# A change to a kernel

A Trainium2 kernel in Tile. Each change is traced through the code before it is run; then its result is given, and at the end why.

## The inputs

From the reference program:

~~~python
D_MODEL = 1024
BATCH = 1
SEQ = 512
DEPTH = 2
CHUNK = 64
N_EVEN = (DEPTH + 1) // 2
N_ODD = DEPTH // 2
D_FF = 2816
DEEPNORM_ALPHA = (2 * DEPTH) ** 0.25
DEEPNORM_BETA = (8 * DEPTH) ** -0.25
LN_EPS = 1e-5
NEG_INF = -1e30
ATT_HEAD_DIM = 64
ATT_WIDTH = 3 * D_MODEL // 4
ATT_HEADS = ATT_WIDTH // ATT_HEAD_DIM
N_PREV_CHUNKS = 8
N_BAND = N_PREV_CHUNKS + 1
REL_CLIP = 128
SSM_WIDTH = D_MODEL - ATT_WIDTH
SSM_GROUP = 16
SSM_GROUPS = SSM_WIDTH // SSM_GROUP
SSM_STATE = 64
DT_MIN = 1e-3
DT_MAX = 1e-1
POOL_WINDOWS = (2, 4, 8, 16)
POOL_WIDTH = D_MODEL // 2
POOL_GROUP = POOL_WIDTH // len(POOL_WINDOWS)
SGU_WIDTH = D_MODEL - POOL_WIDTH
SGU_CHUNK = 128
SGU_HEADS = 4
SGU_HEAD_DIM = SGU_WIDTH // SGU_HEADS
AB_IN = 3 * ATT_WIDTH + SSM_WIDTH
CD_IN = POOL_WIDTH + 2 * SGU_WIDTH
kernel_name = 'hybrid_chunk_causal_encoder'
_first_inputs = setup_inputs
_narrow_inputs = setup_inputs
~~~

The reference program's inputs, by name, type and shape:

~~~text
x: float32 [1, 512, 1024]
ln_g: float32 [2, 3, 1024]
ln_b: float32 [2, 3, 1024]
ffn_w_gate: float32 [2, 2, 1024, 2816]
ffn_w_up: float32 [2, 2, 1024, 2816]
ffn_w_down: float32 [2, 2, 2816, 1024]
ab_w_in: float32 [1, 1024, 2560]
ab_w_out: float32 [1, 1024, 1024]
att_rel_bias: float32 [1, 12, 257]
ssm_a_re: float32 [1, 16, 64]
ssm_a_im: float32 [1, 16, 64]
ssm_log_dt: float32 [1, 16]
ssm_b_re: float32 [1, 16, 64, 16]
ssm_b_im: float32 [1, 16, 64, 16]
ssm_c_re: float32 [1, 16, 16, 64]
ssm_c_im: float32 [1, 16, 16, 64]
ssm_d: float32 [1, 256]
ssm_w_glu: float32 [1, 256, 256]
ssm_b_glu: float32 [1, 256]
cd_w_in: float32 [1, 1024, 1536]
cd_w_out: float32 [1, 1024, 1024]
pool_w: float32 [1, 4, 128, 128]
pool_scale: float32 [1, 512]
sgu_ln_g: float32 [1, 512]
sgu_ln_b: float32 [1, 512]
sgu_w_s: float32 [1, 4, 128, 128]
sgu_b_s: float32 [1, 4, 128]
~~~

## The kernel

This version passes the check below. Parts that the changes do not touch are left out, as marked.

~~~python
import math
from contextlib import contextmanager
from functools import partial
import concourse.bass as bass
import concourse.tile as tile
from concourse import mybir
from concourse.masks import make_identity
from concourse._compat import with_exitstack
F32 = mybir.dt.float32
F32R = mybir.dt.float32r
I32 = mybir.dt.int32
AF = mybir.ActivationFunctionType
ALU = mybir.AluOpType
P = 128
SEQ = 512
D = 1024
NT = SEQ // P
NK = D // P
# ... lines 19 to 23 left out
G = 16
GH = 16
SCH = 8
NC = SEQ // SCH
ALPHA = float(4 ** 0.25)
EPS = 1e-5
RAW = 4
# ... lines 31 to 44 left out
class Trunk:
    def __init__(self, ctx, tc):
# ... lines 47 to 59 left out
        self.ps = ctx.enter_context(tc.tile_pool(name="psum", bufs=8, space=bass.MemoryType.PSUM))
        self.pending, self.mid = [], []
        self.got, self.coming = [], []
        self.dram = ctx.enter_context(tc.tile_pool(name="dram", bufs=1, space=bass.MemoryType.DRAM))
    @contextmanager
    def as_written(self, *engines, after=()):
# ... lines 66 to 68 left out
        start = next(k for k in reversed(range(len(ins))) if ins[k] is last) + 1
# ... lines 70 to 76 left out
    def split(self, src, hi, lo, scale=1.0):
        nc = self.nc
        nc.scalar.activation(out=hi, in_=src, func=AF.Copy, scale=scale)
        if isinstance(scale, float) and scale == 1.0:
            nc.vector.tensor_tensor(out=lo, in0=src, in1=hi.bitcast(F32), op=ALU.subtract)
        else:
            nc.vector.scalar_tensor_tensor(out=lo, in0=src, scalar=scale, in1=hi.bitcast(F32),
                                           op0=ALU.mult, op1=ALU.subtract)
    def load(self, ap, shape):
        if self.got:
            return self.got.pop(0)
        return self.halves(self.fetch(ap, shape), shape)
    def fetch(self, ap, shape):
        raw = self.w.tile([P] + shape, F32, tag="raw", name="raw", bufs=RAW)
        self.nc.sync.dma_start(raw, ap)
        return raw
    def hi_lo(self, shape):
        return [self.w.tile([P] + shape, F32R, tag=n, name=n) for n in ("whi", "wlo")]
    def halves(self, raw, shape):
        hi, lo = self.hi_lo(shape)
        self.split(raw, hi, lo)
        return hi, lo
    def load_next(self):
        if self.coming:
            self.got, got = [], self.got
            got.append(self.load(*self.coming.pop(0)))
            self.got = got
    def mm3(self, ps, ah, al, bh, bl, start, stop, onto=False):
        mm = partial(self.nc.tensor.matmul, skip_group_check=onto)
        mm(ps, ah, bh, start=start, stop=False)
        mm(ps, ah, bl, start=False, stop=False)
        mm(ps, al, bh, start=False, stop=stop)
    def to_xt(self, t, src, hs=(0, 1)):
        for h in hs:
# ... lines 111 to 113 left out
                self.nc.tensor.transpose(p[:, j * P:(j + 1) * P], src[:, k * P:(k + 1) * P], self.ident)
            pv = p.rearrange("p (j c) -> p j c", j=4)
            self.split(pv, self.xh[:, 4 * h:4 * h + 4, t * P:(t + 1) * P],
                       self.xl[:, 4 * h:4 * h + 4, t * P:(t + 1) * P])
    def rstd(self, var, scale, eps):
        nc = self.nc
        v = self.sm.tile([P, 2], F32, name="rs")
# ... lines 121 to 131 stand in the diff
            self.add_to(z[:, h * 512:(h + 1) * 512], p, yscale, s[:, h:h + 1])
        self.ln_rest(t, z, s, (p0, p1), g, b, out, spill, keep)
    def add_to(self, zz, p, scale, total=None):
        self.nc.vector.scalar_tensor_tensor(out=zz, in0=p, scalar=scale, in1=zz, op0=ALU.mult, op1=ALU.add,
                                            **({} if total is None else {"accum_out": total}))
    def ln_rest(self, t, z, s, junk, g, b, out=None, spill=None, keep=False):
        nc = self.nc
        nmu = s[:, 2:3]
        nc.vector.scalar_tensor_tensor(out=nmu, in0=s[:, 0:1], scalar=s[:, 1:2], in1=self.cst[:, 1:2],
                                       op0=ALU.add, op1=ALU.mult)
# ... lines 142 to 148 stand in the diff
        if out is not None:
            for h in range(2):
                c = slice(h * 512, h * 512 + 512)
                nc.vector.scalar_tensor_tensor(out=n[:, c], in0=n[:, c], scalar=rs, in1=b[:, c], op0=ALU.mult, op1=ALU.add)
                nc.sync.dma_start(out[:, c], n[:, c])
            return
        nc.vector.scalar_tensor_tensor(out=n, in0=n, scalar=rs, in1=b, op0=ALU.mult, op1=ALU.add)
        def finish():
            self.to_xt(t, n)
            to = n if spill is not None and not keep else z
            nc.scalar.activation(out=to, in_=n, func=AF.Copy, scale=ALPHA)
            if spill is not None:
                nc.sync.dma_start(spill[t], to)
# ... lines 162 to 165 left out
    def cols(self, bks, stat, a=0, b=SEQ):
        for k in range(NK):
            if k == NK // 2 and self.mid:
                self.mid.pop()()
            for bk, f in bks:
                hi, lo = stat(k, f)
                self.mm3(bk[:, a:b], hi, lo, self.xh[:, k, a:b], self.xl[:, k, a:b], k == 0, k == NK - 1)
    def load_x(self, x, xt):
        w, sync = self.coming, self.nc.sync.dma_start
        def ask(t, h):
            c = slice(512 * h, 512 * h + 512)
            sync(xt[t][:, c], x[t * P:(t + 1) * P, c])
        raw = []
        for h in range(2):
            raw.append(self.fetch(*w[h]))
            ask(0, h)
            ask(1, h)
        bk = self.bank()
        for i in range(WARM):
            self.nc.tensor.transpose(bk[:, 0:P], self.ident, self.ident)
        order = mybir.EngineType.Activation, mybir.EngineType.DVE
        self.got = [self.hi_lo(w[i][1]) for i in range(4)]
        with self.as_written(*order):
            self.split(raw[0], *self.got[0])
            for t in range(2):
                self.to_xt(t, xt[t], (0,))
        ins = self.nc.cur_bb.bb.instructions
        last = [next(i for i in reversed(ins) if i.engine == e) for e in order]
        half = next(i for i in reversed(ins) if i.engine == mybir.EngineType.PE)
        n = len(ins)
        raw.append(self.fetch(*w[2]))
        sync(xt[2], x[2 * P:3 * P])
        raw.append(self.fetch(*w[3]))
        sync(xt[3], x[3 * P:4 * P])
# ... lines 200 to 202 left out
        got = list(self.got)
        def rest():
            with self.as_written(*order, after=last):
                self.split(raw[1], *got[1])
                for t in range(2):
                    self.to_xt(t, xt[t], (1,))
                for i in (2, 3):
                    self.split(raw[i], *got[i])
        self.mid = [rest]
        for t in range(2, NT):
            self.pending.append(lambda t=t: self.to_xt(t, xt[t]))
    def gated(self, fg, wg, wu, keep=1):
        bk, jobs = {}, []
        for m, W in enumerate((wg, wu)):
            Wv = W.rearrange("(k p) f -> p k f", p=P)
            for f in range(2):
                bk[m, f] = self.bank()
            wt = [self.load(Wv[:, kh * 4:kh * 4 + 4, fg * 256:fg * 256 + 256], [4, 256]) for kh in range(2)]
            jobs.append(([(bk[m, f], f) for f in range(2)],
                         lambda k, f, wt=wt: [w[:, k % 4, f * P:f * P + P] for w in wt[k // 4]]))
            if not self.pending:
                self.cols(*jobs.pop())
        if jobs:
            self.cols(*jobs[0], 0, 256)
            self.flush(keep)
            self.mid = [self.flush] if self.pending else []
            self.cols(*jobs[1], 0, 256)
            for m in range(2):
                self.cols(*jobs[m], 256, SEQ)
        return bk
    def plain(self, bk, at, tiles):
        for f in range(2):
# ... lines 235 to 254 stand in the diff
        tq = [pool.tile([P, 2, 4, 256], F32R, tag=f"t{i}", name=f"t{i}") for i in range(4)]
        def whole(out, i, j):
            q = [x[:, 4 * i:4 * i + 4, 256 * j:256 * j + 256].bitcast(F32) for x in (self.xh, self.xl)]
            tt(out=out, in0=q[0], in1=q[1], op=ALU.add)
        def minus(out, a, b):
            tt(out=out, in0=a, in1=b, op=ALU.subtract)
        def keep(i, src):
            self.split(src, tq[i][:, 0], tq[i][:, 1])
# ... lines 263 to 277 left out
    def gated7(self, fg, wg, wu, tq, at, hb, tile):
        tt, act = self.nc.vector.tensor_tensor, self.nc.scalar.activation
        shape = [4, 256]
        X, Y, V, Z = (self.bank() for _ in range(4))
        a11, a12, a21, a22 = (self.fetch(W.rearrange("(k p) f -> p k f", p=P)[:, 4 * kh:4 * kh + 4, fg * 256:fg * 256 + 256],
                                         shape) for W in (wg, wu) for kh in range(2))
        def xq(i, j):
            return [x[:, 4 * i:4 * i + 4, 256 * j:256 * j + 256] for x in (self.xh, self.xl)]
        def part(bk, w, b, start=True):
            for r in range(2):
                for k in range(4):
                    c = slice((1 - r) * P, (2 - r) * P)
                    self.mm3(bk[:, r * 256:r * 256 + 256], w[0][:, k, c], w[1][:, k, c], b[0][:, k], b[1][:, k],
                             start and r == k == 0, k == 3, True)
        w1 = self.halves(a11, shape)
        w2 = self.halves(a12, shape)
        s1 = tile("b11", shape)
        tt(out=s1, in0=a21, in1=a22, op=ALU.add)
        w5 = self.halves(s1, shape)
        part(X, w1, xq(0, 0))
        g = [at.tile([P, SEQ], F32, name="th") for _ in range(2)]
        act(out=g[0], in_=X, func=AF.Copy)
        tt(out=a21, in0=a11, in1=a21, op=ALU.subtract)
        tt(out=a11, in0=s1, in1=a11, op=ALU.subtract)
        w6 = self.halves(a11, shape)
        part(Y, w2, xq(1, 0))
        tt(out=a12, in0=a12, in1=a11, op=ALU.subtract)
        w3 = self.halves(a12, shape)
        part(V, w5, [tq[0][:, i] for i in range(2)])
# ... lines 307 to 313 stand in the diff
        w7 = self.halves(a21, shape)
        part(V, w3, xq(1, 1), False)
        tt(out=g[1], in0=g[1], in1=V, op=ALU.add)
        act(out=g[1], in_=g[1], func=AF.Silu)
        part(Z, w4, [tq[3][:, i] for i in range(2)])
        act(out=flat[:, 0:512], in_=Z, func=AF.Copy)
        part(X, w7, [tq[2][:, i] for i in range(2)], False)
# ... lines 321 to 328 stand in the diff
        tt = nc.vector.tensor_tensor
        wv = wd.rearrange("(j two p) d -> two p j d", two=2, p=P)
        b11, b12, b21, b22 = (wv[i][:, :, c:c + 512] for i in range(2) for c in (0, 512))
        units = [js[i:i + 2] for i in range(0, len(js), 2)]
        Y, Z, X, V = ([self.bank() for _ in range(2)] for _ in range(4))
        def part(b, banks, u, w, start, stop, onto=False):
            hi, lo = w
# ... lines 336 to 342 stand in the diff
                self.add_to(xt[2 * half + t][:, col * 512:col * 512 + 512], banks[t], scale)
        held = []
        for u in units:
            shape, rows = [len(u), 512], slice(u[0], u[-1] + 1)
            at_end = u is units[0], u is units[-1]
            w11, w12 = (tile(n, shape) for n in ("b11", "b12"))
            w21 = self.fetch(b21[:, rows], shape)
            p2 = self.halves(w21, shape)
            nc.sync.dma_start(w11, b11[:, rows])
            p1 = self.halves(w11, shape)
            nc.sync.dma_start(w12, b12[:, rows])
            w22 = self.fetch(b22[:, rows], shape)
            t1 = self.w.tile([P] + shape, F32, tag="raw", name="raw", bufs=RAW)
            tt(out=t1, in0=w11, in1=w12, op=ALU.add)
            tt(out=w12, in0=w12, in1=w22, op=ALU.add)
            tt(out=w11, in0=w11, in1=w12, op=ALU.add)
            tt(out=w21, in0=w21, in1=w11, op=ALU.add)
            q4 = self.halves(w21, shape)
            q5 = self.halves(t1, shape)
# ... lines 362 to 368 stand in the diff
        take(X, 0, 0, 0.5)
        take(V, 1, 1, 0.5)
        for u, shape, rows, w11, w12 in held:
# ... lines 372 to 388 stand in the diff
            for t in range(NT):
                part(F, t, hi, lo)
        kept = [(keep or self.load)(wd[F * P:F * P + P], [D]) for F in Fs[-res:]]
        each = each()
        next(each)
        for t in range(NT):
            for h in range(2):
                for r in range(res):
                    part(Fs[-res + r], t, *kept[r], hs=(h,))
                self.flush(1)
            each.send((t, bk[t]))
    def ffn1(self, wg, wu, wd, g_ap, b_ap, spill, fetch, side, cut=5, n7=3, res=4):
        nc, tc = self.nc, self.tc
        n0 = NF // 2 - n7
# ... lines 403 to 409 stand in the diff
                with tc.tile_pool(name="act0", bufs=1, reuse_waits="tile") as a0:
                    act = {f: tiles(a0, f) for f in range(2 * cut)}
                    act.update(last)
                    steps = iter(())
                    for fg in range(n0):
                        if fg == 1:
                            steps = side([a0.tile([P, 2048], F32R if i == LATE - 1 else F32, name=f"side{i}")
                                          for i in range(LATE)])
                        if fg:
                            for _ in zip(range(S5STEPS[fg - 1]), steps):
                                pass
                        self.plain(self.gated(fg, wg, wu, 0), at, [act[2 * fg], act[2 * fg + 1]])
                    for _ in steps:
                        pass
                    xt = fetch()
                    def add():
                        t, p = yield
                        while True:
                            for h in range(2):
                                self.add_to(xt[t][:, h * 512:h * 512 + 512], p[h], 0.5)
                            t, p = yield
                    self.usual(range(2 * cut), act, wd, res, add)
# ... lines 432 to 446 stand in the diff
                        self.load_next()
# ... lines 448 to 471 stand in the diff
                        bk = self.gated(fg, wg, wu)
                        if fg < n7:
                            self.quarters(bk, at, hb)
                    sl = slot()
                    if fg < n7:
# ... lines 477 to 489 stand in the diff
                        next(sums)
                    if fg == 0 and fetch is not None:
                        xt = fetch()
                    if fg + 1 in first:
                        self.seven(list(range(first[first.index(fg + 1) - 1], fg + 1)), slots, xt, wd, held)
            n = [0]
            def keep(rows, shape):
# ... lines 497 to 503 stand in the diff
                g, b = self.ln_params(g_ap, b_ap, ap, "t0")
                t, p = yield
                while True:
                    if t < NT - 1:
                        self.load_next()
# ... lines 509 to 515 stand in the diff
        ba = []
        def part(bk, t, c, h, hi, lo, i):
            sh, sl = stat[c]
            self.mm3(bk, sh[:, t * P:t * P + P], sl[:, t * P:t * P + P], hi, lo, i == 0, i == 7)
        def fetch(grp, h):
            raw = Wv[:, grp[0]:grp[1] + 1, h * 512:h * 512 + 512]
            return self.load(raw, [2, 512])
        nxt = fetch(groups[0], 0)
        yield
        for gi, grp in enumerate(groups):
            hi, lo = nxt
            if gi == 0:
                ba += [self.bank() for _ in range(NT)]
            for i, c in enumerate(grp):
                for t in range(NT):
                    part(ba[t], t, c, 0, hi[:, i], lo[:, i], gi * 2 + i)
                    if i == 1 and t == 0 and gi < 3:
# ... lines 533 to 539 stand in the diff
                hi, lo = kept[gi]
                for i, c in enumerate(grp):
                    part(bb, t, c, 1, hi[:, i], lo[:, i], gi * 2 + i)
                if gi == 1:
                    self.flush(1)
            if t >= NT - 2:
                self.load_next()
            self.ln_tile(t, get_z(t), ba[t], bb, 1.0, g, b, None, spill)
# ... lines 548 to 554 left out
    def vexp(self, x, xc, kf, p):
# ... lines 556 to 559 left out
        ts(out=kf, in0=kf, scalar1=MAGIC, scalar2=None, op0=ALU.subtract)
        stt(out=xc, in0=kf, scalar=-LN2_HI, in1=xc, op0=ALU.mult, op1=ALU.add)
        stt(out=xc, in0=kf, scalar=-LN2_LO, in1=xc, op0=ALU.mult, op1=ALU.add)
        ts(out=p, in0=xc, scalar1=1.0 / math.factorial(8), scalar2=None, op0=ALU.mult)
        for i in range(7, 0, -1):
            stt(out=p, in0=p, scalar=1.0 / math.factorial(i), in1=xc, op0=ALU.add, op1=ALU.mult)
# ... lines 566 to 569 left out
    def s5_prepare(self, pk_ap, slots):
# ... lines 571 to 574 left out
        self.s5d = {n: self.dram.tile([P, G * P], F32, name="s5" + n) for n in ("bh", "bl", "ch", "cl", "th", "tl")}
        self.s5r = [self.dram.tile([P, G * NC], F32, name=f"s5r{i}") for i in range(2)]
        self.us_d = self.dram.tile([SEQ, G * GH], F32, name="us_d")
        tt, ts, stt = nc.vector.tensor_tensor, nc.vector.tensor_scalar, nc.vector.scalar_tensor_tensor
        free = [[t, 0] for t in slots[:-1]]
        def take(*shape):
            n = math.prod(shape)
# ... lines 582 to 591 left out
        are, aim, ldt = (pk[:, i * G:(i + 1) * G] for i in range(3))
# ... lines 593 to 610 left out
        tt(out=m, in0=dt, in1=are, op=ALU.mult)
# ... lines 612 to 614 left out
        tt(out=r, in0=dt, in1=aim, op=ALU.mult)
# ... lines 616 to 621 left out
        tt(out=x2, in0=r, in1=r, op=ALU.mult)
# ... lines 623 to 642 left out
        tt(out=PR[:, :, 1:2], in0=mg.unsqueeze(2), in1=cn.unsqueeze(2), op=ALU.mult)
        tt(out=PI[:, :, 1:2], in0=mg.unsqueeze(2), in1=sn.unsqueeze(2), op=ALU.mult)
# ... lines 645 to 667 left out
        tt(out=den, in0=are, in1=are, op=ALU.mult)
        tt(out=t1, in0=aim, in1=aim, op=ALU.mult)
        tt(out=den, in0=den, in1=t1, op=ALU.add)
        nc.vector.reciprocal(out=den, in_=den)
        tt(out=cr, in0=nr, in1=are, op=ALU.mult)
        tt(out=t1, in0=ni, in1=aim, op=ALU.mult)
        tt(out=cr, in0=cr, in1=t1, op=ALU.add)
        tt(out=cr, in0=cr, in1=den, op=ALU.mult)
        tt(out=ci, in0=ni, in1=are, op=ALU.mult)
        tt(out=t1, in0=nr, in1=aim, op=ALU.mult)
        tt(out=ci, in0=ci, in1=t1, op=ALU.subtract)
        tt(out=ci, in0=ci, in1=den, op=ALU.mult)
        crb = cr.unsqueeze(2).to_broadcast([P, G, GH])
        cib = ci.unsqueeze(2).to_broadcast([P, G, GH])
        V = take(G, GH)
        W = take(G, GH)
        X = take(G, GH)
        z = take(G, GH)
        ts(out=X, in0=bsw, scalar1=sgn, scalar2=None, op0=ALU.mult)
        tt(out=V, in0=bst, in1=crb, op=ALU.mult)
        tt(out=z, in0=X, in1=cib, op=ALU.mult)
        tt(out=V, in0=V, in1=z, op=ALU.subtract)
        tt(out=W, in0=X, in1=crb, op=ALU.mult)
        tt(out=z, in0=bst, in1=cib, op=ALU.mult)
# ... lines 692 to 700 left out
        tt(out=t1, in0=mg, in1=mg, op=ALU.mult)
        tt(out=t2, in0=t1, in1=t1, op=ALU.mult)
        tt(out=self.mag8, in0=t2, in1=t2, op=ALU.mult)
        for _ in range(3):
# ... lines 705 to 758 left out
    def mix_ab(self, W, Wout, rel, wglu, g_ap, b_ap, xspill, spill):
        nc, tc = self.nc, self.tc
        Wv = W.rearrange("(k p) f -> p k f", p=P)
        tt, ts, stt = nc.vector.tensor_tensor, nc.vector.tensor_scalar, nc.vector.scalar_tensor_tensor
        with tc.tile_pool(name="m1", bufs=1, reuse_waits="tile") as m1, \
                tc.tile_pool(name="m2", bufs=2, reuse_waits="tile") as m2:
# ... lines 765 to 779 left out
            def values(r, tiles):
# ... lines 781 to 783 left out
                for t in tiles:
                    bk = self.bank()
                    for k in range(NK):
                        hi, lo = weights[f"v{r}"][k // 4]
# ... lines 788 to 796 left out
            def qk(p, out):
                for nm, sc in (("q", -0.125), ("k", 1.0)):
                    hi, lo = weights[nm + str(p)][0]
# ... lines 800 to 819 left out
            def scores(p, q_h, q_l, k_h, k_l, pr):
                pr += [m2.tile([P, 1280], F32, tag="pr", name="pr") for _ in range(2)]
                sums = [self.sm.tile([P, 4], F32, name="sums") for _ in range(2)]
                mx = [self.sm.tile([P, 4], F32, name="mx") for _ in range(2)]
                for tiles in ((0, 1), (2,), (3,)):
                    banks = [self.bank() for _ in range(2)]
# ... lines 826 to 845 left out
                    for h in range(2):
                        sm = sums[h][:, tiles[0]:tiles[-1] + 1]
                        nc.vector.reciprocal(out=sm, in_=sm)
                        for i in tiles:
                            pi = pr[h][:, off[i]:off[i] + (i + 1) * P]
                            nc.scalar.activation(out=pi, in_=pi, func=AF.Copy, scale=sums[h][:, i:i + 1])
# ... lines 852 to 856 left out
                for _ in range(NSLOTS - 11):
                    yield
            yf = [None]
            def weigh(n, pr):
                p, h = n // 2, n % 2
                if h == 0:
                    yf[0] = m1.tile([P, SEQ], F32, tag="yf", name="yf")
                tmp = m1.tile([P, SEQ], F32, tag="ytmp", name="ytmp")
# ... lines 865 to 871 left out
                for parts in (((0, 0, 512),), ((1, 0, 384),), ((2, 0, 256), (3, 256, 128))):
# ... lines 873 to 876 left out
                    for j, o, w in parts:
                        for i in range(j, NT):
                            nc.tensor.transpose(bk[:, n:n + P], pr[:, off[i] + j * P:off[i] + (j + 1) * P], self.ident)
                            n += P
                    ph = m2.tile([P, SEQ], F32R, tag="ph", name="ph")
                    pl = m2.tile([P, SEQ], F32R, tag="pl", name="pl")
                    self.split(bk[:, :n], ph[:, :n], pl[:, :n])
# ... lines 884 to 888 left out
                mine, other = slice(64 * h, 64 * h + 64), slice(64 - 64 * h, 128 - 64 * h)
                nc.scalar.activation(out=tmp[mine], in_=pv[other], func=AF.Copy)
                tt(out=yf[0][mine], in0=pv[mine], in1=tmp[mine], op=ALU.add)
                if h == 1:
                    y = m1.tile([P, 2, SEQ], F32R, tag="vy", name=f"y{p}", bufs=6)
                    self.split(yf[0], y[:, 0], y[:, 1])
                    stat[p] = (y[:, 0], y[:, 1])
                yield
            def s5_in(tiles):
                hl = weights["us"]
                for t in tiles:
                    bk = self.bank()
                    for k in range(NK):
                        hi, lo = hl[k // 4]
                        self.mm3(bk[:, 0:256], self.xh[:, k, t * P:t * P + P], self.xl[:, k, t * P:t * P + P],
                                 hi[:, k % 4], lo[:, k % 4], k == 0, k == NK - 1)
                    ut = m1.tile([P, 256], F32, tag="tg", name="ut", bufs=2)
# ... lines 906 to 912 stand in the diff
                                      self.us_d.rearrange("(c t) d -> c t d", t=SCH)[:, :, j * P:(j + 1) * P])
                nc.scalar.activation(out=z, in_=zt.rearrange("c t (g h) -> c g t h", h=GH), func=AF.Copy)
                yield
                yield
                uv, lv = (x.rearrange("p (j g) c -> p g j c", j=2) for x in (uh, ul))
                for q in range(2):
# ... lines 919 to 922 left out
                    qs = slice(4 * q, 4 * q + 4)
                    self.split(bk.rearrange("p (g j c) -> p g j c", j=2, c=NC), uv[:, qs], lv[:, qs])
                    yield
            def s5_s():
                sh = m1.tile([P, G, NC], F32R, tag="ssh", name="ssh")
                sl = m1.tile([P, G, NC], F32R, tag="ssl", name="ssl")
                for x in (sh, sl):
                    nc.gpsimd.memset(x.bitcast(F32)[:, :, 0:1], 0.0)
                return sh, sl
            def mats(name, gc, tags=None):
                out = []
                for i, x in enumerate("hl"):
                    if tags:
                        t = m1.tile([P, 4, P], F32R, tag=tags[i], name="st" + x)
                    else:
                        t = m2.tile([P, 4, P], F32R, tag="st" + x, name="st" + x)
# ... lines 939 to 942 left out
            def s5_state(j, uh, ul, sh, sl):
                gs = slice(8 * j, 8 * j + 8)
                rc = m1.tile([P, 512], F32, tag="rc", name="rc")
                rs = m1.tile([P, 512], F32, tag="rs", name="rs")
# ... lines 947 to 950 left out
                for q in range(2):
                    bh, bl = m[q]
                    for i in range(4):
                        g = 4 * q + i
                        self.mm3(bk[:, g * NC:(g + 1) * NC], bh[:, i], bl[:, i], uh[:, 8 * j + g], ul[:, 8 * j + g],
# ... lines 956 to 958 left out
                a, b, c = (m1.tile([P, 512], F32, tag="t" + x, name="t" + x) for x in "abc")
                yield
                top, bot = slice(0, 64), slice(64, 128)
# ... lines 962 to 969 left out
                yield from rotate(bk, a, b, ALU.subtract)
# ... lines 971 to 1003 left out
            def s5_turn(z, gth, banks):
                for q in range(2):
# ... lines 1006 to 1009 left out
                    banks.append(src)
                    views = [x.rearrange("p j (c t) -> p t j c", t=SCH)[:, 4 * q:4 * q + 4] for x in gth]
                    self.split(src, *views)
                    yield
            def s5_glu(gh, gl, banks):
                hi, lo = weights["glu"]
                yh = m1.tile([P, 2, SEQ], F32R, tag="ssh", name="ybh")
                yl = m1.tile([P, 2, SEQ], F32R, tag="ssl", name="ybl")
                for j in range(2):
                    bk = self.bank()
                    for k in range(2):
                        self.mm3(bk, hi[:, k, j * P:(j + 1) * P], lo[:, k, j * P:(j + 1) * P], gh[:, k], gl[:, k],
# ... lines 1022 to 1024 left out
                    th = m1.tile([P, 512], F32, tag="tg", name="th5", bufs=2)
                    nc.scalar.activation(out=th, in_=bk, func=AF.Tanh, scale=0.25, bias=self.bg[:, j:j + 1])
                    tv = th.rearrange("p (c t) -> p t c", t=SCH)
                    for q in range(2):
                        tq = tv[:, 4 * q:4 * q + 4]
                        stt(out=tq, in0=tq, scalar=1.0, in1=banks[q][:, :, j], op0=ALU.add, op1=ALU.mult)
                    self.split(th, yh[:, j], yl[:, j], 0.25)
                    stat[6 + j] = (yh[:, j], yl[:, j])
                    yield
            stat = [None] * 8
            def every(g):
                for _ in g:
# ... lines 1037 to 1050 left out
            u = [m1.tile([P, G, NC], F32R, tag=t, name=t) for t in ("uh", "ul")]
# ... lines 1052 to 1056 left out
            for i, _ in enumerate(qk(0, cur)):
                if i == 13:
                    next(su)
            every(su)
            every(values(0, (3,)))
            ask_qk(0, 1)
            def get_z(t):
# ... lines 1064 to 1070 stand in the diff
                    ss.extend(s5_s())
                    yield from s5_state(0, *u, *ss)
                    yield from values(1, (0, 1))
                if p == 1:
                    yield from s5_state(1, *u, *ss)
                    yield from values(1, (2, 3))
                    ask_out(0, 0)
                if p == 2:
                    ys.append(m1.tile([P, SCH, P], F32, tag="sz", name="sz"))
# ... lines 1080 to 1084 left out
                if p == 4:
                    yield from values(2, (2, 3))
                    gth.extend(m1.tile([P, 2, SEQ], F32R, tag=t, name="g" + t) for t in ("uh", "ul"))
                    yield from s5_turn(ys[0], gth, banks)
                    glu.append(s5_glu(*gth, banks))
                    for _ in range(2):
                        next(glu[0])
                        yield
                    next(proj)
                    yield
                if p == 5:
                    yield from glu[0]
                    for _ in zip(range(28), proj):
# ... lines 1098 to 1104 left out
            def ask_glu():
                weights["glu"] = self.load(wglu.rearrange("(k p) f -> p k f", p=P), [2, 256])
            ahead[4, 5] = (ask_glu,)
            def pair(p, cur):
                pr = []
                yield from scores(p, *cur, pr)
                a, b = (weigh(2 * p + h, pr[h]) for h in range(2))
                for _ in range(3):
                    next(a)
                    yield
                for _ in range(2):
# ... lines 1116 to 1118 left out
                for _ in b:
                    yield
            with self.as_written(mybir.EngineType.PE):
                for p in range(NPAIR):
# ... lines 1123 to 1126 left out
                    for _ in pair(p, cur):
# ... lines 1128 to 1141 left out
    def mix_cd(self, W, Wout, pool_w, pool_s, ln2, wsT, b_s, xt, g_ap, b_ap):
        nc, tc = self.nc, self.tc
        Wv = W.rearrange("(k p) f -> p k f", p=P)
        tt, ts, stt = nc.vector.tensor_tensor, nc.vector.tensor_scalar, nc.vector.scalar_tensor_tensor
        PAD = 16
        with tc.tile_pool(name="n1", bufs=1, reuse_waits="tile") as n1, \
                tc.tile_pool(name="n2", bufs=2, reuse_waits="tile") as n2:
            wv = [self.load(Wv[:, kq * 2:kq * 2 + 2, 1024:1536], [2, 512]) for kq in range(4)]
            bks = [self.bank() for _ in range(NT)]
            for t in range(NT):
                if t >= 2:
                    self.flush(NT - 1 - t)
                for k in range(NK):
                    hi, lo = wv[k // 2]
# ... lines 1156 to 1195 left out
            stat = []
            def cols(c0):
                hi, lo = self.load(Wv[:, :, c0:c0 + P], [NK, P])
# ... lines 1199 to 1203 left out
            def pool_in(g, bk):
                w = 2 << g
                a = pad[0]
                nc.scalar.activation(out=a[:, PAD:], in_=bk, func=AF.Copy)
                cur = a
                for i in range(g + 1):
                    d = 1 << i
                    nx = pad[1 + i % 2]
                    tt(out=nx[:, PAD:], in0=cur[:, PAD:], in1=cur[:, PAD - d:PAD + SEQ - d], op=ALU.add)
                    cur = nx
                m = n2.tile([P, SEQ], F32, tag="pm", name="pm")
                stt(out=m[:, w - 1:], in0=cur[:, PAD + w - 1:], scalar=1.0 / w, in1=a[:, PAD + w - 1:],
                    op0=ALU.mult, op1=ALU.subtract)
                tt(out=m[:, 0:w - 1], in0=cur[:, PAD:PAD + w - 1], in1=inv[:, 0:w - 1], op=ALU.mult)
                tt(out=m[:, 0:w - 1], in0=m[:, 0:w - 1], in1=a[:, PAD:PAD + w - 1], op=ALU.subtract)
                mh = n2.tile([P, SEQ], F32R, tag="mh", name="mh")
                ml = n2.tile([P, SEQ], F32R, tag="ml", name="ml")
                self.split(m, mh, ml)
                pooled[g] = (mh, ml)
            def result(i, src, scale):
                yh = n1.tile([P, SEQ], F32R, name=f"yh{i}")
                yl = n1.tile([P, SEQ], F32R, name=f"yl{i}")
                self.split(src, yh, yl, scale)
                stat.append((yh, yl))
            def pool_out(g):
                bk = self.bank()
                self.mm3(bk, pwh[:, g], pwl[:, g], *pooled[g], True, True)
                result(g, bk, psc[:, g:g + 1])
            def gate_in(h, bk):
                u = n2.tile([P, SEQ], F32, tag="v", name="u")
                tmp = n2.tile([P, SEQ], F32, tag="vt", name="vt")
                self.gelu2(bk, u, tmp)
                ug[h] = u
            def gate_out(h):
                sv = self.bank()
                for n in range(NT):
                    self.mm3(sv[:, n * P:(n + 1) * P], vh[n][:, h * P:(h + 1) * P], vl[n][:, h * P:(h + 1) * P],
# ... lines 1241 to 1254 left out
            pool_out(2)
            gate_in(1, cols(5 * P))
            pool_out(3)
            gate_out(0)
            gate_in(2, cols(6 * P))
            gate_out(1)
# ... lines 1261 to 1267 stand in the diff
                      cd_in, cd_out, pool_w, pool_s, sgu_ln, wsT, b_s, out):
    k = Trunk(ctx, tc)
    s0 = [k.dram.tile([P, D], F32, name=f"s0_{t}") for t in range(NT)]
    s1 = [k.dram.tile([P, D], F32, name=f"s1_{t}") for t in range(NT)]
    def first(*Ws):
        k.coming = []
        for W, c0, n in Ws:
            Wv, w = W.rearrange("(k p) f -> p k f", p=P), 1024 // n
            k.coming += [(Wv[:, i * w:i * w + w, c0:c0 + n], [w, n]) for i in range(8 // w)]
    with tc.tile_pool(name="xa", bufs=1, reuse_waits="tile") as xa:
        def x_tiles():
            pairs = [xa.tile([P, 2, D], F32, tag=f"x{i}", name=f"x{i}") for i in range(2)]
            return [pairs[t // 2][:, t % 2] for t in range(NT)]
        def x_again():
            xt = x_tiles()
            for t in range(NT):
                tc.nc.sync.dma_start(xt[t], x[t * P:(t + 1) * P])
                tc.nc.scalar.activation(out=xt[t], in_=xt[t], func=AF.Copy, scale=ALPHA)
            return xt
        def side(slots):
            return k.s5_prepare(s5pk, [xa.tile([P, 2048], F32, tag=f"x{i}", name=f"xs{i}") for i in range(2)] + slots)
        first((wg[0, 0], 0, 256), (wu[0, 0], 0, 256))
        k.load_x(x, x_tiles())
        first((ab_in, 2 * AW, 256))
        k.ffn1(wg[0, 0], wu[0, 0], wd[0, 0], ln_g[0, 0], ln_b[0, 0], s0, x_again, side)
    first((wg[0, 1], 0, 256))
    k.mix_ab(ab_in, ab_out, rel, w_glu, ln_g[0, 1], ln_b[0, 1], s0, s1)
    with tc.tile_pool(name="xb", bufs=1, reuse_waits="tile") as xb:
        xt = [xb.tile([P, D], F32, name=f"xb{t}") for t in range(NT)]
        def x_back():
            for t in range(NT):
                tc.nc.sync.dma_start(xt[t], s1[t])
            return xt
        first((wg[1, 0], 0, 256), (wu[1, 0], 0, 256))
        k.ffn7(xt, wg[0, 1], wu[0, 1], wd[0, 1], ln_g[0, 2], ln_b[0, 2], fetch=x_back)
        first((cd_in, 1024, 512))
        k.ffn7(xt, wg[1, 0], wu[1, 0], wd[1, 0], ln_g[1, 0], ln_b[1, 0])
        first((wg[1, 1], 0, 256))
        k.mix_cd(cd_in, cd_out, pool_w, pool_s, sgu_ln, wsT, b_s, xt, ln_g[1, 1], ln_b[1, 1])
        k.ffn7(xt, wg[1, 1], wu[1, 1], wd[1, 1], ln_g[1, 2], ln_b[1, 2], out=out)
def _layout(i):
    import numpy as np
    idx = np.clip(128 + np.arange(P)[:, None] - np.arange(256)[None, :], -128, 128) + 128
    are, aim = (np.tile(i[n][0].T, (2, 1)) for n in ("ssm_a_re", "ssm_a_im"))
# ... lines 1312 to 1314 left out
    dcol = np.tile(i["ssm_d"][0].reshape(G, GH).T, (SCH, 1))
# ... lines 1316 to 1318 left out
    return {
        "x": i["x"][0], "ln_g": i["ln_g"], "ln_b": i["ln_b"],
        "wg": i["ffn_w_gate"], "wu": i["ffn_w_up"], "wd": i["ffn_w_down"],
# ... lines 1322 to 1346 left out
~~~

## The check

Each version is built for the chip and then run in the instruction-level simulator with its race detector on. The run must end, and the outputs must be finite and agree with the reference within bounds. A version can fail by a data race, a semaphore race, a deadlock, NaN or inf, wrong values, a read of memory that it has not written, or a refusal by the build. The simulator fills memory that was never written with NaN and refuses most reads of bytes that still belong to an earlier tile. Tile gives a tile its slot at its first write; tiles of one tag take their slots in the order in which the code first writes them, while other ready work may be reordered; a deadlock over slots is found when the kernel is built.

## Change 1, to the kernel above

~~~diff
--- before.py
+++ after.py
@@ -121,11 +121,15 @@
         nc.gpsimd.tensor_scalar(out=v[:, 0:1], in0=var, scalar1=scale, scalar2=eps, op0=ALU.mult, op1=ALU.add)
         nc.gpsimd.tensor_tensor(out=v[:, 1:2], in0=v[:, 0:1], in1=self.cst[:, 0:1], op=ALU.pow)
         return v[:, 1:2]
-    def ln_params(self, g_ap, b_ap, pool, tag=None):
-        gb = pool.tile([P, 2, D], F32, **({"tag": tag} if tag else {}), name="lngb")
-        for i, ap in enumerate((g_ap, b_ap)):
-            self.nc.sync.dma_start(gb[:, i], ap.partition_broadcast(P))
-        return gb[:, 0], gb[:, 1]
+    def ln_params(self, g_ap, b_ap, pool=None, tag=None):
+        if pool:
+            gb = pool.tile([P, 2, D], F32, tag=tag, name="lngb")
+            g, b = gb[:, 0], gb[:, 1]
+        else:
+            g, b = (self.w.tile([P, D], F32, tag="raw", name=n, bufs=RAW) for n in ("lng", "lnb"))
+        self.nc.sync.dma_start(g, g_ap.partition_broadcast(P))
+        self.nc.sync.dma_start(b, b_ap.partition_broadcast(P))
+        return g, b
     def ln_tile(self, t, z, p0, p1, yscale, g, b, out=None, spill=None, keep=False):
         s = self.sm.tile([P, 6], F32, name="st")
         for h, p in enumerate((p0, p1)):
@@ -142,7 +146,7 @@
         for h, p in enumerate(junk):
             nc.scalar.activation(out=p, in_=z[:, h * 512:(h + 1) * 512], func=AF.Square, bias=nmu,
                                  accum_out=s[:, 3 + h:4 + h])
-        n = self.w.tile([P, D], F32, tag="raw", name="n", bufs=RAW)
+        n = self.w.tile([P, D], F32, tag="zf", name="zf", bufs=2)
         nc.vector.scalar_tensor_tensor(out=n, in0=z, scalar=nmu, in1=g, op0=ALU.add, op1=ALU.mult)
         nc.gpsimd.tensor_tensor(out=s[:, 5:6], in0=s[:, 3:4], in1=s[:, 4:5], op=ALU.add)
         rs = self.rstd(s[:, 5:6], 1.0 / D, EPS)
@@ -235,20 +239,21 @@
             th = at.tile([P, SEQ], F32, name="th")
             self.nc.scalar.activation(out=th, in_=bk[0, f], func=AF.Silu)
             self.nc.vector.tensor_tensor(out=th, in0=th, in1=bk[1, f], op=ALU.mult)
-            self.split(th, *tiles[f])
+            self.split(th.rearrange("p (a c) -> p a c", a=2), *tiles[f])
     def quarters(self, bk, at, hb):
         for f in range(2):
             th = at.tile([P, SEQ], F32, name="th")
             self.nc.scalar.activation(out=th, in_=bk[0, f], func=AF.Silu)
-            self.nc.vector.tensor_tensor(out=hb[:, 0:3:2] if f else hb[:, 1::6], in0=th.rearrange("p (a c) -> p a c", a=2),
+            self.nc.vector.tensor_tensor(out=hb[:, 1 - f::2], in0=th.rearrange("p (a c) -> p a c", a=2),
                                          in1=bk[1, f].rearrange("p (a c) -> p a c", a=2), op=ALU.mult)
     def blocks(self, hb, sl):
         tt = self.nc.vector.tensor_tensor
-        tt(out=hb[:, 3], in0=hb[:, 7], in1=hb[:, 2], op=ALU.subtract)
-        tt(out=hb[:, 5], in0=hb[:, 1], in1=hb[:, 7], op=ALU.subtract)
-        tt(out=hb[:, 4], in0=hb[:, 3], in1=hb[:, 1], op=ALU.subtract)
-        tt(out=hb[:, 6], in0=hb[:, 0], in1=hb[:, 4], op=ALU.add)
-        self.split(hb[:, 0:7], sl[:, 0], sl[:, 1])
+        self.split(hb[:, 0:3], sl[:, 0:3], sl[:, 7:10])
+        tt(out=hb[:, 2], in0=hb[:, 3], in1=hb[:, 2], op=ALU.subtract)
+        tt(out=hb[:, 3], in0=hb[:, 1], in1=hb[:, 3], op=ALU.subtract)
+        tt(out=hb[:, 1], in0=hb[:, 2], in1=hb[:, 1], op=ALU.subtract)
+        tt(out=hb[:, 0], in0=hb[:, 0], in1=hb[:, 1], op=ALU.add)
+        self.split(hb, sl[:, 3:7], sl[:, 10:14])
     def token_sums(self, pool, scratch):
         tt = self.nc.vector.tensor_tensor
         A, B, C = (scratch[:, i * 1024:(i + 1) * 1024].rearrange("p (k c) -> p k c", k=4) for i in range(3))
@@ -307,7 +312,7 @@
         tt(out=g[0], in0=g[0], in1=Y, op=ALU.add)
         act(out=g[0], in_=g[0], func=AF.Silu)
         flat = hb.rearrange("p q c -> p (q c)")
-        act(out=flat[:, 768:1280], in_=V, func=AF.Copy)
+        act(out=flat[:, 512:1024], in_=V, func=AF.Copy)
         w4 = self.halves(a22, shape)
         part(X, w6, [tq[1][:, i] for i in range(2)], False)
         act(out=g[1], in_=X, func=AF.Copy)
@@ -321,8 +326,8 @@
         def two(x):
             return x.rearrange("p (r c) -> p r c", r=2)
         tt(out=hb[:, 0:2], in0=two(X), in1=hb[:, 0:2], op=ALU.subtract)
-        tt(out=hb[:, 2::5], in0=two(X), in1=hb[:, 3:5], op=ALU.add)
-        for h, u in enumerate((hb[:, 0:2], hb[:, 2::5])):
+        tt(out=hb[:, 2:4], in0=two(X), in1=hb[:, 2:4], op=ALU.add)
+        for h, u in enumerate((hb[:, 0:2], hb[:, 2:4])):
             tt(out=u, in0=u, in1=two(g[h]), op=ALU.mult)
     def seven(self, js, slots, xt, wd, tile):
         nc = self.nc
@@ -336,7 +341,7 @@
             for i, j in enumerate(u):
                 for t in range(2):
                     c = slice(t * P, t * P + P)
-                    self.mm3(banks[t], slots[j][:, 0, b, c], slots[j][:, 1, b, c], hi[:, i], lo[:, i],
+                    self.mm3(banks[t], slots[j][:, b, c], slots[j][:, 7 + b, c], hi[:, i], lo[:, i],
                              start and i == 0, stop and i == len(u) - 1, onto)
         def take(banks, half, col, scale):
             for t in range(2):
@@ -362,7 +367,7 @@
             part(0, Y, u, p2, *at_end)
             part(2, Z, u, q4, *at_end)
             part(1, X, u, p1, *at_end)
-            part(3, V, u, q5, *at_end)
+            part(5, V, u, q5, *at_end)
             held.append((u, shape, rows, w11, w12))
         take(Y, 0, 0, 0.5)
         take(Z, 1, 0, 0.5)
@@ -372,17 +377,18 @@
             part(4, X, u, self.halves(w11, shape), False, u is units[-1], True)
         take(X, 0, 1, -0.5)
         for u, shape, rows, w11, w12 in held:
-            part(6, V, u, self.load(b22[:, rows], shape), False, u is units[-1], True)
+            part(3, V, u, self.load(b22[:, rows], shape), False, u is units[-1], True)
         take(V, 0, 1, 0.5)
         for u, shape, rows, w11, w12 in held:
-            part(5, X, u, self.halves(w12, shape), False, u is units[-1], True)
+            part(6, X, u, self.halves(w12, shape), False, u is units[-1], True)
         take(X, 1, 1, -0.5)
         take(X, 1, 0, 0.5)
     def usual(self, Fs, act, wd, res, each, keep=None):
         bk = [[self.bank() for _ in range(2)] for _ in range(NT)]
         def part(F, t, hi, lo, hs=(0, 1)):
             for h in hs:
-                self.mm3(bk[t][h], act[F][0][:, t * P:t * P + P], act[F][1][:, t * P:t * P + P],
+                c = slice(t % 2 * P, t % 2 * P + P)
+                self.mm3(bk[t][h], act[F][0][:, t // 2, c], act[F][1][:, t // 2, c],
                          hi[:, h * 512:h * 512 + 512], lo[:, h * 512:h * 512 + 512], F == Fs[0], F == Fs[-1])
         for F in Fs[:-res]:
             hi, lo = self.load(wd[F * P:F * P + P], [D])
@@ -403,7 +409,7 @@
         with tc.tile_pool(name="act", bufs=1, reuse_waits="tile") as ap, \
                 tc.tile_pool(name="at", bufs=2, reuse_waits="tile") as at:
             def tiles(pool, f):
-                a = pool.tile([P, 2, SEQ], F32R, name=f"act{f}")
+                a = pool.tile([P, 2, 2, SEQ // 2], F32R, name=f"act{f}")
                 return a[:, 0], a[:, 1]
             last = {f: tiles(ap, f) for f in range(2 * cut, 2 * n0)}
             with self.as_written(mybir.EngineType.PE):
@@ -432,15 +438,15 @@
                 with tc.tile_pool(name="act7", bufs=1, reuse_waits="tile") as a7:
                     slots = {}
                     for fg in range(n0, n0 + n7):
-                        slots[fg] = a7.tile([P, 2, 7, 256], F32R, name=f"sl{fg}")
-                        hb = a7.tile([P, 8, 256], F32, tag="hb", name="hb")
+                        slots[fg] = a7.tile([P, 14, 256], F32R, name=f"sl{fg}")
+                        hb = a7.tile([P, 4, 256], F32, tag="hb", name="hb")
                         self.quarters(self.gated(fg, wg, wu), at, hb)
                         self.blocks(hb, slots[fg])
                     self.seven(list(range(n0, n0 + n7)), slots, xt, wd,
                                lambda n, shape: a7.tile([P] + shape, F32, tag=f"{n}_{shape[0]}", name=n))
             Fs = range(2 * cut, 2 * n0)
             def norm():
-                g, b = self.ln_params(g_ap, b_ap, ap)
+                g, b = self.ln_params(g_ap, b_ap)
                 t, p = yield
                 while True:
                     if t >= NT - 2:
@@ -448,24 +454,24 @@
                     self.ln_tile(t, xt[t], *p, 0.5, g, b, None, spill, True)
                     t, p = yield
             self.usual(Fs, last, wd, res, norm)
-    def ffn7(self, xt, wg, wu, wd, g_ap, b_ap, out=None, fetch=None, groups=(3, 3, 3), res=4, sevens=(3, 5, 6, 8, 9)):
+    def ffn7(self, xt, wg, wu, wd, g_ap, b_ap, out=None, fetch=None, groups=(3, 3, 3), res=4, sevens=(2, 3, 5, 6, 8, 9, 10)):
         first = [sum(groups[:i]) for i in range(len(groups) + 1)]
         n7 = first[-1]
         with self.tc.tile_pool(name="act", bufs=1, reuse_waits="tile") as ap, \
                 self.tc.tile_pool(name="at", bufs=2, reuse_waits="tile") as at:
             slots, act = {}, {}
-            def held(n, shape, dt=F32):
-                return ap.tile([P] + shape, dt, tag=n, name=n, bufs=2)
+            def held(n, shape):
+                return ap.tile([P] + shape, F32, tag=f"{n}_{math.prod(shape)}", name=n)
             def slot():
-                return ap.tile([P, 2, 7, 256], F32R, tag="sl", name="sl", bufs=max(groups))
+                return ap.tile([P, 14, 256], F32R, tag="sl", name="sl", bufs=max(groups))
             with self.as_written(mybir.EngineType.PE):
-                scratch = slot().bitcast(F32).rearrange("p a b c -> p (a b c)")
+                scratch = slot().bitcast(F32).rearrange("p a c -> p (a c)")
                 sums = self.token_sums(ap, scratch)
                 tq = next(sums)
                 for fg in range(NF // 2):
                     by7, hb = fg in sevens, None
                     if by7 or fg < n7:
-                        hb = at.tile([P, 8, 256], F32, tag="hb", name="hb", bufs=1)
+                        hb = at.tile([P, 4, 256], F32, tag="hb", name="hb", bufs=1)
                     if by7:
                         self.gated7(fg, wg, wu, tq, at, hb, held)
                     else:
@@ -477,13 +483,11 @@
                         slots[fg] = sl
                         self.blocks(hb, sl)
                     else:
-                        flat = sl.rearrange("p a b c -> p (a b c)")
                         for f in range(2):
-                            act[2 * fg + f] = [flat[:, i * 1024 + (1 - f) * 512:i * 1024 + (1 - f) * 512 + 512] for i in range(2)]
+                            act[2 * fg + f] = [sl[:, 4 * f + 2 * i:4 * f + 2 * i + 2] for i in range(2)]
                         if by7:
-                            v = flat[:, 0:2048].rearrange("p (i r h c) -> p i r h c", i=2, r=2, h=2)
-                            for h, q in enumerate((hb[:, 0:2], hb[:, 2::5])):
-                                self.split(q, v[:, 0, :, h], v[:, 1, :, h])
+                            for f in range(2):
+                                self.split(hb[:, 1 - f::2], *act[2 * fg + f])
                         else:
                             self.plain(bk, at, [act[2 * fg], act[2 * fg + 1]])
                     if fg < 2:
@@ -497,7 +501,8 @@
                 n[0] += 1
                 if n[0] % 2 == 0:
                     return self.load(rows, shape)
-                w = [held(i, shape, F32R) for i in ("b11", "b12")]
+                w = ap.tile([P, 2] + shape, F32R, tag=f"t{n[0]}", name="kept")
+                w = [w[:, i] for i in range(2)]
                 self.split(self.fetch(rows, shape), *w)
                 return w
             def norm():
@@ -509,7 +514,7 @@
                     self.ln_tile(t, xt[t], *p, 0.5, g, b, None if out is None else out[t * P:(t + 1) * P])
                     t, p = yield
             self.usual(range(2 * n7, NF), act, wd, res, norm, keep)
-    def out_proj(self, W, stat, order, get_z, g_ap, b_ap, pool, spill=None):
+    def out_proj(self, W, stat, order, get_z, g_ap, b_ap, spill=None):
         Wv = W.rearrange("(c p) d -> p c d", p=P)
         groups = [order[i:i + 2] for i in range(0, 8, 2)]
         res = {}
@@ -533,7 +538,7 @@
                         nxt = fetch(groups[gi + 1], 0)
                     yield
         kept = [fetch(grp, 1) for grp in groups]
-        g, b = self.ln_params(g_ap, b_ap, pool)
+        g, b = self.ln_params(g_ap, b_ap)
         for t in range(NT):
             bb = self.bank()
             for gi, grp in enumerate(groups):
@@ -906,7 +911,7 @@
                     nc.scalar.activation(out=ut, in_=bk[:, 0:256], func=AF.Copy)
                     nc.sync.dma_start(self.us_d[t * P:(t + 1) * P], ut)
             def s5_u(uh, ul):
-                zt = m2.tile([P, SCH, P], F32, tag="pr", name="zt")
+                zt = self.w.tile([P, SCH, P], F32, tag="zf", name="zt", bufs=2)
                 z = m1.tile([P, 8, SCH, GH], F32, tag="sz", name="sz")
                 for j in range(2):
                     nc.sync.dma_start(zt[j * NC:(j + 1) * NC],
@@ -1064,7 +1069,7 @@
                 z = m2.tile([P, D], F32, tag="pr", name="z")
                 nc.sync.dma_start(z, xspill[t])
                 return z
-            proj = self.out_proj(Wout, stat, [0, 1, 2, 3, 6, 7, 4, 5], get_z, g_ap, b_ap, m1, spill)
+            proj = self.out_proj(Wout, stat, [0, 1, 2, 3, 6, 7, 4, 5], get_z, g_ap, b_ap, spill)
             ss, ys, gth, banks, glu = [], [], [], [], []
             def others(p):
                 if p == 0:
@@ -1261,7 +1266,7 @@
             gate_in(3, cols(7 * P))
             gate_out(2)
             gate_out(3)
-            for _ in self.out_proj(Wout, stat, list(range(8)), lambda t: xt[t], g_ap, b_ap, n1):
+            for _ in self.out_proj(Wout, stat, list(range(8)), lambda t: xt[t], g_ap, b_ap):
                 pass
 @with_exitstack
 def kernel_body(ctx, tc, x, ln_g, ln_b, wg, wu, wd, ab_in, ab_out, rel, s5pk, w_glu,
~~~

### Trace

1. Hunks in order.
 - `ln_params`: with no pool, gain and bias become two tiles of tag `raw` (RAW=4).
 - `ln_rest`: `n` moves from `raw` to tag `zf`, bufs 2.
 - `plain`, `quarters`, `blocks`: two-half views, `hb` of 4 blocks, and a new block order in `sl`.
 - `gated7`: V goes to `flat[:, 512:1024]`, and half 1 to `hb[:, 2:4]`.
 - `seven`: index is `b` for hi and `7 + b` for lo; blocks 3, 5, 6 are renumbered.
 - `usual`: `t // 2` plus a 128-column slice.
 - `ffn1`: act tile `[P,2,2,256]`, slot `[P,14,256]`, `hb` `[P,4,256]`.
 - `ffn7`: `sevens` gains 2 and 10; `held` tags go by size, bufs 1; `keep` uses tags `t1`, `t3`.
 - `out_proj` loses `pool`; `zt` moves to `zf`; two call sites follow.

2. Do the blocks keep their meaning? Old `quarters` put f0 in blocks 1 and 7 and f1 in blocks 0 and 2. New `hb[:, 1 - f::2]` gives f0 blocks 1, 3 and f1 blocks 0, 2, so old 7 is new 3.
 Old values: S3 = h7−h2, S5 = h1−h7, S4 = S3−h1, S6 = h0+S4.
 New, in order: hb2 = h3−h2 (S3). hb3 = h1−h3 (S5), where hb1 and hb3 are still original. hb1 = hb2−h1 (S4). hb0 = h0+hb1 (S6).
 The first split has already taken h0, h1, h2 into `sl[0:3]` and `sl[7:10]`; Tile orders the overwrites after those reads. The second split puts S6, S4, S3, S5 at 3, 4, 5, 6 with lo at 10 to 13.

3. Does `seven` follow? q5 used 3 (S3), now 5. The w11 product keeps 4 (S4). The b22 product used 6 (S6), now 3. The w12 product used 5 (S5), now 6. Blocks 0, 1, 2 are unchanged, and lo at `7 + b` reaches at most 13 of 14. All four indices agree with step 2.

4. `gated7`. In `part`, r=0 takes weight columns 128:256, so f1 comes first and f0 second. Z goes to `flat[:, 0:512]`, which is hb0 and hb1; V goes to 512:1024, which is hb2 and hb3. The add in place over `hb[:, 2:4]` reads exactly that. The result is f1/f0 of token half 0, then f1/f0 of half 1, matching `quarters`. Each vector op still has one PSUM input, X, and one SBUF input; all four blocks are written before any reader.

5. Act layout in `ffn7`: `sl[:, 4 * f + 2 * i:4 * f + 2 * i + 2]` gives f0 hi 0:2, lo 2:4; f1 hi 4:6, lo 6:8. No overlap, all below 14. The split reads `hb[:, 1::2]` for f0, which is half 0 then half 1. In `usual`, t=0 reads half 0 columns 0:128, t=1 half 0 columns 128:256, t=3 half 1 columns 128:256. `plain` rearranges `th` to the same `[P,2,256]`. In `ffn1`, `a[:, 0]` of `[P,2,2,256]` has that shape too. `scratch` flattens 14·256 = 3584 elements, and `token_sums` takes 3072.

6. Is `tq` ready when `gated7` runs at fg=2? The generator is advanced once before the loop and once after each of fg=0 and fg=1 (`if fg < 2:`). No later advance exists, so any contents used at fg=3 in the passing code were already issued by fg=2. Its body is partly left out. At fg=10, the last trip (NF//2 = 11 by D_FF=2816), `tq` is still held; `t1` and `t3` are taken only afterwards in `keep`, and `t0` in `norm`.

7. `keep`: n runs 1, 2, 3, 4. Odd calls use `t1` and `t3`, `[P,2,1024]` = 8 KiB, the size of a `tq` tile. In code order the last `part` on `tq[1]` and `tq[3]` precedes, so the first write waits for a release that does not depend on it. The two halves live until the last tile under different tags.

8. Can one buffer of `held` deadlock? A group of three gives units of shape [2,512] and [1,512]: tags `b11_1024`, `b12_1024`, `b11_512`, `b12_512`. Both units are alive together, each in its own tag. `gated7`'s `s1`, [4,256], also takes `b11_1024`. At fg=2, `s1` is last read by `tt(out=a11, in0=s1, ...)` and `halves(s1)`, before `seven` loads w11. At fg=3, `s1` follows `part(4, ...)`, the last reader of w11. At most one tile per tag lives in code order.

9. Can two `zf` slots run out? Lines 162 to 165 are left out; the visible `finish` closure reads `n` later. In `usual`, `flush(1)` runs before each `each.send`. After t=0: one pending; t=1: nothing flushed, two live; t=2: tile 0 finishes, tile 2 takes its slot; t=3: tile 1 finishes. `out_proj` flushes at `gi == 1` before `ln_tile`, the same count. Live maximum is two, equal to bufs. The tightest place is `zt`: it reads `us_d` rows of every token tile, so `s5_in` of tile 3, hence the last `finish`, has to come first; both slots are then free. `zt` ends at the copy into `z`, well before `out_proj` makes its first `n`.

10. Can `raw` run out? Gain and bias hold two of four from `ln_params` until the fourth `ln_tile`. Between, only `load_next` fetches, one tile at a time, released after its split. `kept` has already been converted into hi/lo tiles. The four simultaneous fetches of `gated7` come at fg=2 or later, when both parameters have had their last read. `ffn7` itself uses `t0`, so no conflict there. Each is 4 KiB, equal to a raw tile, and each is fully written by its DMA before `in1=g` and `in1=b`.

11. Space. `zf` adds 8 KiB to `self.w`. `ffn1`, `mix_ab` and `mix_cd` each lose an 8 KiB `lngb`, and `ffn1` 4 KiB of `hb` besides. In `ffn7`: `hb` falls from 8192 to 4096 bytes, `held` from 4·4096 = 16384 to 2·4096 + 2·2048 = 12288; together −8192, against +8192. Net zero, so the passing fit is retained. `sl` stays at 14336 bytes.

12. Calls and operands. `out_proj` call sites drop `m1` and `n1`, so `spill` lands in its position. `math` is imported. `held` has no caller with a dtype left. Splits read F32 and write F32R views; matmul stationary slices are 128 contiguous columns. In-place vector ops overlap exactly, in fp32 with two tensor inputs, so the split-port hazard that the Trainium skill's VectorE page describes does not arise. Two more feed-forward groups take the seven-product form, adding a few fp32 roundings of the size already accepted for five.

13. Weighing: the remaining risks are the unseen pending lines, the exact tie of space in `ffn7`, and slightly larger rounding. The riskiest new access is `n` in a two-slot `zf`; `self.flush(1)` ahead of each `ln_tile` closes it. The forecast is that the version should pass.

Verdict before the run: it passes the check (chance of passing: 84 in 100).

### Result

The version passed the check. It also gave the right result on a Trainium2 chip.

## Why change 1 passed

A near version deadlocked:

~~~text
DeadlockException: Deadlock detected!
Tile b11_8764 (needed by I-8768, InstActivation from kernel.py::79) is waiting for a slot of tag 'b11_1024' of pool 'act' (bufs=1); all of that tag's slots are held by b11_8752.
Tile whi_8995 (needed by I-8997, InstActivation from kernel.py::79) is waiting for a slot of tag 'whi' (without tag= or offset=, a tile's tag is its name) of pool 'w' (bufs=5); all of that tag's slots are held by whi_8760, whi_8772, whi_8805, whi_8848, whi_8906.
[cut]
~~~

From that version to this one (the hunks that bear on the fault; 8 others are left out):

~~~diff
--- before.py
+++ after.py
@@ -462,8 +461,8 @@
                 self.tc.tile_pool(name="at", bufs=2, reuse_waits="tile") as at:
             slots, act = {}, {}
-            def held(n, shape, dt=F32):
-                return ap.tile([P] + shape, dt, tag=f"{n}_{math.prod(shape)}", name=n)
+            def held(n, shape):
+                return ap.tile([P] + shape, F32, tag=f"{n}_{math.prod(shape)}", name=n)
             def slot():
-                return ap.tile([P, 15, 256], F32R, tag="sl", name="sl", bufs=max(groups))
+                return ap.tile([P, 14, 256], F32R, tag="sl", name="sl", bufs=max(groups))
             with self.as_written(mybir.EngineType.PE):
                 scratch = slot().bitcast(F32).rearrange("p a c -> p (a c)")
@@ -501,5 +502,6 @@
                 if n[0] % 2 == 0:
                     return self.load(rows, shape)
-                w = [held(i, shape, F32R) for i in ("b11", "b12")]
+                w = ap.tile([P, 2] + shape, F32R, tag=f"t{n[0]}", name="kept")
+                w = [w[:, i] for i in range(2)]
                 self.split(self.fetch(rows, shape), *w)
                 return w
~~~

The rule comes from the code and the message: a kept weight lives until the last token tile, so two kept weights cannot share a tag with one slot.

`usual` builds four `kept` entries before its last loop, and every token tile reads all four. Calls 1 and 3 of `keep` take storage from pool `act`. In the near version they ran `w = [held(i, shape, F32R) for i in ("b11", "b12")]`. With shape `[D]` that is tag `b11_1024` with one slot. The third call's tile could get it only after the first call's tile was released, yet the first tile is read up to the last token tile, whose banks are first written, in the code order of their tag, after the `to_xt` banks of token tile 0, and these need products of the third. The message fits: `b11_8764`, needed by an InstActivation, waits for `b11_8752`. Line 79 is the first activation in `split`, and only `keep` has a `b11` tile first written that way; the names `b11_8752`, `whi_8760`, `b11_8764` and `whi_8772` match calls 1 to 4 in order. The `whi` wait, with five slots held, is likely downstream.

This version uses `tag=f"t{n[0]}"`, that is `t1` and `t3`, one tile each. Their earlier `tq` tiles are last read by `gated7` at fg=10, before `keep`, so that release depends on nothing in `keep`. The older kernel shared `b11` and `b12` safely because `held` had `bufs=2`.

The trace in hindsight. Steps 7 and 8 decided it: distinct tags `t1` and `t3` for the kept halves, and one live tile per single-slot `held` tag.

Step 4 is false in "Each vector op still has one PSUM input, X, and one SBUF input": the final multiply by `two(g[h])` has two SBUF inputs and none in PSUM, and the `g[1]` add reads V. These forms are legal, so nothing follows. Step 8 calls `part(4, ...)` the last reader of w11; the last reader is the split inside `self.halves(w11, shape)` in that call, and the products read its halves, so the conclusion stands.

Step 13 ranks `n` in `zf` riskiest; the near run broke on the kept tiles instead. Step 9 rests on left-out `flush` and pending lines, step 6 on the left-out end of `token_sums`. The pass settles the slot, space and rounding doubts for this version. The byte counts of step 11 recount correctly.

To carry over. When a pool tag is cut from two slots to one, list every caller that still reaches that tag by name and size, and check whether two of its tiles must live until the same last reader.
